# A change to a kernel

A Trainium2 kernel in Tile for eight cores. Each change is traced through the code before it is run; then its result is given, and at the end why.

## The inputs

From the reference program:

~~~python
D_MODEL = 1024
BATCH = 1
SEQ = 512
DEPTH = 4
N_MIXERS = 3
HEAD_DIM = 64
N_HEADS = D_MODEL // HEAD_DIM
Q_BLOCK = 128
NSA_KV_GROUPS = 4
NSA_CMP_LEN = 32
NSA_CMP_STRIDE = 16
NSA_CMP_HIDDEN = 256
NSA_SEL_LEN = 64
NSA_TOP_N = 16
NSA_WINDOW = 512
NSA_IN_DIM = N_HEADS * HEAD_DIM + 6 * NSA_KV_GROUPS * HEAD_DIM + 3 * N_HEADS
SB_IN_DIM = 3 * N_HEADS * HEAD_DIM
SWA_KV_HEADS = 2
SWA_WINDOW = 128
SWA_IN_DIM = (N_HEADS + 2 * SWA_KV_HEADS) * HEAD_DIM
D_FF = 2816
CONV_WIDTH = 3
RMS_EPS = 1e-6
NEG_INF = -1e30
SEL_FORCE = 1e4
N_NSA_LAYERS = (DEPTH + 2) // 3
N_SB_LAYERS = (DEPTH + 1) // 3
N_SWA_LAYERS = DEPTH // 3
kernel_name = "hybrid_nsa_stickbreak_swasink_convffn"
_drawn_inputs = setup_float32
def setup_float32(seed: int = 0) -> dict:
    key = jax.random.key(0)
    ks = jax.random.split(key, 20)
    f32 = jnp.float32
    hd = N_HEADS * HEAD_DIM
    def nrm(k, shape, fan_in):
        return jax.random.normal(k, shape, f32) * fan_in ** -0.5
    return {
        'x': jax.random.normal(ks[0], (BATCH, SEQ, D_MODEL), f32),
        'norm_g': 1.0 + 0.1 * jax.random.normal(ks[1], (DEPTH, 4, D_MODEL), f32),
        'nsa_w_in': nrm(ks[2], (N_NSA_LAYERS, D_MODEL, NSA_IN_DIM), D_MODEL),
        'nsa_cmp_pos': 0.1 * jax.random.normal(ks[3], (N_NSA_LAYERS, 2, NSA_CMP_LEN, HEAD_DIM), f32),
        'nsa_cmp_w1': nrm(ks[4], (N_NSA_LAYERS, 2, NSA_CMP_LEN * HEAD_DIM, NSA_CMP_HIDDEN), NSA_CMP_LEN * HEAD_DIM),
        'nsa_cmp_w2': nrm(ks[5], (N_NSA_LAYERS, 2, NSA_CMP_HIDDEN, HEAD_DIM), NSA_CMP_HIDDEN),
        'nsa_w_out': nrm(ks[6], (N_NSA_LAYERS, hd, D_MODEL), hd),
        'sb_w_in': nrm(ks[7], (N_SB_LAYERS, D_MODEL, SB_IN_DIM), D_MODEL),
        'sb_w_out': nrm(ks[8], (N_SB_LAYERS, hd, D_MODEL), hd),
        'swa_w_in': nrm(ks[9], (N_SWA_LAYERS, D_MODEL, SWA_IN_DIM), D_MODEL),
        'swa_sinks': 0.5 * jax.random.normal(ks[10], (N_SWA_LAYERS, N_HEADS), f32),
        'swa_w_out': nrm(ks[11], (N_SWA_LAYERS, hd, D_MODEL), hd),
        'ffn_w_up': nrm(ks[12], (DEPTH, D_MODEL, 2 * D_FF), D_MODEL),
        'ffn_conv_w': nrm(ks[13], (DEPTH, CONV_WIDTH, 2 * D_FF), CONV_WIDTH),
        'ffn_conv_b': 0.02 * jax.random.normal(ks[14], (DEPTH, 2 * D_FF), f32),
        'ffn_w_down': nrm(ks[15], (DEPTH, D_FF, D_MODEL), D_FF),
    }
def setup_float32(seed=0):
    import zlib
    import numpy as np
    out = dict(_drawn_inputs(seed))
    spreads = {}
    factors = {}
    for name, (base, spread) in spreads.items():
        noise = np.random.default_rng([zlib.crc32(name.encode()), seed]).standard_normal(out[name].shape)
        drawn = base * np.exp(spread * noise) if base else spread * noise
        out[name] = jnp.asarray(drawn.astype(out[name].dtype))
    for name, factor in factors.items():
        out[name] = (out[name] * factor).astype(out[name].dtype)
    return out
def setup_inputs():
    return {k: jnp.asarray(v).astype(jnp.bfloat16) for k, v in setup_float32(0).items()}
~~~

## The kernel

This version passes the check below. Parts that the changes do not touch are left out, as marked.

~~~python
import ml_dtypes
import numpy as np
import concourse.bass as bass
from concourse import mybir
BF = mybir.dt.bfloat16
F32 = mybir.dt.float32
ACTF = mybir.ActivationFunctionType
OP = mybir.AluOpType
AX = mybir.AxisListType
RG = [list(range(8))]
NEG = -1.0e30
D, S, H, DH, FF = 1024, 512, 16, 64, 2816
FC = FF // 8
EPS = 1e-6
JP = [128, 128, 96]
def input_shard_spec():
    return {"x": (None, ("core_a", "core_b", "hbm"), None)}
def _host_tables():
    p = np.arange(128)
    x = np.arange(512)
    ident = np.eye(128, dtype=np.float32)
    pair = (p[:, None] % 64 == p[None, :] % 64).astype(np.float32)
    mdiag = np.where(p[None, :] >= p[:, None], 0.0, NEG)
    mstrict = np.where(p[None, :] > p[:, None], 0.0, NEG)
    mlow = np.where(p[None, :] < p[:, None], 0.0, NEG)
    ntri = np.where(p[:, None] >= p[None, :], -1.0, 0.0)
    n = np.arange(32)
    swap = np.roll(ident, 64, 1)
    bfc = np.concatenate([ident, pair, swap, mstrict, mdiag, mlow, ntri], 1).astype(np.float32)
    slopes = 2.0 ** (-8.0 * np.arange(1, 17) / 16)
    core = np.zeros((8, 128, 1056), np.float32)
    for c in range(8):
        core[c, :, 0:512] = np.where(x[None, :] - 384 <= p[:, None], slopes[2 * c] * (x[None, :] - 384.0), NEG)
        for hh in range(2):
            s = slopes[2 * c + hh]
            y = np.arange(256)
            dist = 128 + p[:, None] - y[None, :]
            w = np.where((dist >= 0) & (dist < 128), s * (y[None, :] - 128.0), NEG)
            core[c, :, 544 + hh * 256:544 + (hh + 1) * 256] = w
            o = 512 + hh * 16
            for j in range(4):
                core[c, :, o + j] = s * (128 * j + p)
                core[c, :, o + 4 + j] = -s * 128 * j
    t = np.arange(512).reshape(4, 128).T
    cb = np.zeros((8, 128, 2, 4, 32), np.float32)
    for c in range(8):
        for hh in range(2):
            s = slopes[2 * c + hh]
            cb[c, :, hh] = np.where(t[:, :, None] >= (16 * n + 31)[None, None, :], s * (16 * n + 31.0)[None, None, :], NEG)
    cb[..., 31] = NEG
    return bfc, core, cb.reshape(8, 128, 256)
def kernel(tc, ins, outs):
    nc = tc.nc
    out = outs[0]
    V, A, P, T, SP = nc.vector, nc.scalar, nc.gpsimd, nc.tensor, nc.sync
    from contextlib import ExitStack
    es = ExitStack()
    with es:
        const = es.enter_context(tc.sbuf_pool(name="const", bufs=1))
        wp = es.enter_context(tc.sbuf_pool(name="wp", bufs=1))
        st = es.enter_context(tc.sbuf_pool(name="st", bufs=1))
        land = es.enter_context(tc.sbuf_pool(name="land", bufs=1))
        psum = es.enter_context(tc.psum_pool(name="psum", bufs=8))
        def ps(shape=None, dt=F32):
            return psum.tile(shape or [128, 512], dt, name="ps", tag="ps")
        def tabset(n):
            A.preload_act_table_set(n)
        es.enter_context(tc.manual_schedule(engines={mybir.EngineType.SP, mybir.EngineType.PE, mybir.EngineType.Pool, mybir.EngineType.DVE,
                                                   mybir.EngineType.Activation}))
        pid = SP.partition_id()
        bfc_h, core_h, cb_h = _host_tables()
        t_bfc = nc.inline_tensor(bfc_h.astype(ml_dtypes.bfloat16), name="t_bfc")
        t_core = nc.inline_tensor(core_h, name="t_core")
        t_cb = nc.inline_tensor(cb_h, name="t_cb")
        xb = const.tile([128, 512], BF, name="xb")
        bfc = const.tile([128, 896], BF, name="bfc")
        P.dma_start(out=bfc[:, 0:384], in_=t_bfc[:, 0:384])
        for hf in range(2):
            A.dma_start(out=xb[hf * 64:(hf + 1) * 64, :], in_=ins["x"][0, :, hf * 512:(hf + 1) * 512])
        def load_g(l, rows=(0, 4), g=None, eng=SP):
            if g is None:
                g = wp.tile([128, 4, 512], BF, name="g", tag="g", bufs=2)
            for hf in range(2):
                src = ins["norm_g"][l, rows[0]:rows[1], hf * 512:(hf + 1) * 512]
                (eng if isinstance(eng, tuple) else (eng, eng))[hf].dma_start(out=g[hf * 64:(hf + 1) * 64, rows[0]:rows[1], :],
                             in_=src.unsqueeze(0).broadcast_to([64, rows[1] - rows[0], 512]))
            return g
        gts = {0: load_g(0, (0, 1), eng=(P, A))}
        tabset("natural_log_exp_and_others")
        ident = bfc[:, 0:128]
        swap = bfc[:, 256:384]
        mstrict = bfc[:, 384:512]
        mdiag = bfc[:, 512:640]
        mband = bfc[:, 512:768]
        ntri = bfc[:, 768:896]
        pair = const.tile([128, 128], F32, name="pair")
        nones = const.tile([128, 512], BF, name="nones")
        V.memset(nones[:], -1.0)
        def warm(n, into=None):
            if n:
                d = ps()[:] if into is None else into
                for _ in range(n):
                    T.matmul(d, lhsT=nones[:, 0:128], rhs=nones[:, 0:d.shape[-1]], start=True, stop=True)
        def wslice(w, c0, n, nm, j=None):
            a = w[j, :, c0] if j is not None else w[:, c0]
            return a.rearrange("(k p) c -> p k c", p=128)
        def load_nsa_in(j):
            w = wp.tile([128, 8, 518], BF, name="w_in", tag="w_in", bufs=1)
            W = ins["nsa_w_in"]
            kv = [1024 + t * 256 + (pid // 2) * 64 for t in range(6)]
            def ld(dst0, src0, n):
                SP.dma_start(out=w[:, :, dst0:dst0 + n],
                             in_=W[j, :, bass.ds(src0, n)].rearrange("(k p) c -> p k c", p=128))
# ... lines 114 to 116 left out
            def inc():
                ld(256, kv[0], 64)
                ld(320, kv[1], 64)
            def late():
                ld(384, kv[3], 64)
                ld(448, kv[5], 64)
                ld(512, 2560 + pid * 6, 6)
            WT["late"] = late
            if j == 0:
                WT["inc"] = inc
            else:
                inc()
            return w
        def load_nsa_cmp(l, what):
            j = 0 if l == 0 else 1
            if what == "pos":
                w1 = w1t
                w2 = wp.tile([128, 2, 2, 64], BF, name="w2", tag="w2", bufs=1)
                pos = wp.tile([32, 128], BF, name="pos", tag="pos", bufs=1)
# ... lines 136 to 138 left out
                for c in range(2):
                    SP.dma_start(out=w2[:, c, :, :], in_=ins["nsa_cmp_w2"][j, c].rearrange("(m p) d -> p m d", p=128))
            else:
                SP.dma_start(out=WT["cmp", l][0][what * 64:(what + 1) * 64, :, :],
                             in_=ins["nsa_cmp_w1"][j, what].rearrange("(l d) h -> d l h", d=64))
        def load_sb_in():
            w = wp.tile([128, 8, 384], BF, name="w_in", tag="w_in", bufs=1)
            for t in range(3):
                SP.dma_start(out=w[:, :, t * 128:(t + 1) * 128],
                             in_=ins["sb_w_in"][0, :, bass.ds(t * 1024 + pid * 128, 128)].rearrange("(k p) c -> p k c", p=128))
            return w
        def load_swa_in():
            w = wp.tile([128, 8, 320], BF, name="w_in", tag="w_in", bufs=1)
            W = ins["swa_w_in"]
            kg = (pid // 4) * 64
            for d0, s0, n in [(128, 1024 + kg, 64), (192, 1024 + kg, 64), (0, pid * 128, 128), (256, 1152 + kg, 64)]:
                SP.dma_start(out=w[:, :, d0:d0 + n], in_=W[0, :, bass.ds(s0, n)].rearrange("(k p) c -> p k c", p=128))
            return w
        def load_wo(W, j):
            w = wp.tile([128, 8, 1024], BF, name="wo", tag="wo", bufs=1)
            SP.dma_start(out=w[:], in_=W[j].rearrange("(k p) c -> p k c", p=128))
            return w
        def load_up(l):
            w = wp.tile([128, 8, 2, FC], BF, name="wup", tag="wup", bufs=1)
            for gv in range(2):
                SP.dma_start(out=w[:, :, gv, :],
                             in_=ins["ffn_w_up"][l, :, bass.ds(gv * FF + pid * FC, FC)].rearrange("(k p) c -> p k c", p=128))
            return w
        def load_down(l, j, r0, r1):
            W = ins["ffn_w_down"][l].rearrange("(r q) c -> q r c", q=FC)
            if r0 == 0:
                WT[j, l] = wp.tile([128, 8, 1024], BF, name=f"wd{j}", tag=f"wd{j}", bufs=1)
            n = JP[j]
            SP.dma_start(out=WT[j, l][0:n, r0:r1, :], in_=W[j * 128:j * 128 + n, r0:r1])
        WT = {}
        w1t = land.tile([128, 32, 256], BF, name="w1t")
        gates_n = [0]
        def gate(src):
            gates_n[0] += 1
            t = const.tile([1, 8], src.dtype, name=f"gate{gates_n[0]}")
            SP.dma_start(out=t[0:1, 0:src.shape[-1]], in_=src)
# ... lines 180 to 209 left out
        FP = {"X": [(0, 0, 6)], "F": [(0, 6, 8), (1, 0, 8)], "G": [(2, 0, 4)], "H": [(2, 4, 8)]}
# ... lines 211 to 222 left out
        def run_plan(seg, l, src):
            if plan[seg, l]:
                gate(src)
                for what, ll in plan[seg, l]:
                    fetch(what, ll)
        fetch("in", 0)
        core = const.tile([128, 1056], F32, name="core")
        cbt = const.tile([128, 2, 4, 32], F32, name="cbt")
        bm1 = const.tile([128, 512], F32, name="bm1")
        bm = [core[:, 0:512], bm1[:]]
        bsw = [core[:, 544 + hh * 256:544 + (hh + 1) * 256] for hh in range(2)]
        col = [core[:, 512 + hh * 16:512 + (hh + 1) * 16] for hh in range(2)]
        cp = const.tile([16, 2, FC], BF, name="cp")
        snk = const.tile([128, 2], BF, name="snk")
        sink = const.tile([128, 2], F32, name="sink")
        cpt = const.tile([128, 2, 3, 16], F32, name="cpt")
        def load_core(c0, c1):
            SP.dma_start(out=core[:, c0:c1], in_=t_core[bass.ds(pid, 1), :, c0:c1].rearrange("o p f -> (o p) f"))
        def load_cp():
            for gv in range(2):
                SP.dma_start(out=cp[0:12, gv, :], in_=ins["ffn_conv_w"][:, :, bass.ds(gv * FF + pid * FC, FC)].rearrange("l k c -> (l k) c"))
                SP.dma_start(out=cp[12:16, gv, :], in_=ins["ffn_conv_b"][:, bass.ds(gv * FF + pid * FC, FC)])
            SP.dma_start(out=snk[:], in_=ins["swa_sinks"][0:1, bass.ds(pid * 2, 2)].broadcast_to([128, 2]))
        def conv_params():
            V.tensor_copy(sink[:], snk[:])
            for gv in range(2):
                for j in range(3):
                    n = JP[j]
                    pt = ps([128, 16], BF)
                    T.transpose(pt[0:n, :], cp[:, gv, j * 128:j * 128 + n], ident[0:16, 0:16])
                    V.tensor_copy(cpt[0:n, gv, j, :], pt[0:n, :])
        ag = [[land.tile([128, 8, 2 * n, 64], BF, name=f"ag{k}_{a}") for a, n in enumerate((1, 1, 2))] for k in range(2)]
        aa = [land.tile([128, 8, 64], BF, name=f"aa{k}") for k in range(2)]
        fa = [[land.tile([128, 8, 64], BF, name=f"fa{k}_{j}") for j in range(3)] for k in range(2)]
# ... lines 257 to 260 left out
        def exchange(dst, src, **kw):
            s = cc.sems[semi[0]]
            semi[0] += 1
            inc = cc.remote_dma_broadcast_einops(dst, src, remote_sem=s, **kw)
            cc.wait_inc(s, inc, acquire=[dst])
        h = st.tile([128, 512], F32, name="h", tag="h", bufs=2)
        P.tensor_copy(h[:], xb[:])
        def small(shape, nm, dt=F32):
            return st.tile(shape, dt, name=nm, tag=nm, bufs=2)
        eps_t = const.tile([128, 1], F32, name="eps_t")
        V.memset(eps_t[:], EPS)
        V.tensor_copy(pair[:], bfc[:, 128:256])
        bmask = const.tile([128, 4], F32, name="bmask")
        nag = [0]
        KK = (0, 4, 1, 5, 2, 6, 3, 7)
        def big(nm):
            return st.tile([128, 512], F32, name=nm, tag="y", bufs=5)
        def rstd_row(v):
            pr = ps([128, 64])
            n = v.shape[-1]
            for a in range(n):
                T.matmul(pr[:], lhsT=v[:, a:a + 1].bitcast(mybir.dt.float32r).to_broadcast([128, 128]),
                         rhs=pair[:, 0:64].bitcast(mybir.dt.float32r), start=(a == 0), stop=(a == n - 1))
            ln = small([128, 64], "ln64")
            A.activation(ln[:], pr[:], ACTF.Ln, bias=eps_t[:], scale=1.0 / D)
            rs = small([128, 64], "rs64")
            A.activation(rs[:], ln[:], ACTF.Exp, scale=-0.5)
            return rs
        def gather(halves, rs, first=False):
# ... lines 290 to 297 left out
            for a in range(3):
                n = (2, 2, 4)[a]
                hs = st.tile([128, 4, 64], BF, name="hs", tag="hs", bufs=6)[:, 0:n, :]
# ... lines 301 to 307 left out
        def first_gather(xb, g_ap):
            warm(6)
            ss, sx = small([128, 1], "shh"), small([128, 1], "sx")
            junk = st.tile([128, 512], BF, name="mxj", tag="mxj", bufs=2)
            sq_half(xb[:, 0:256], sx[:])
            V.tensor_tensor_reduce(junk[:, 0:256], xb[:, 256:512], xb[:, 256:512], 1.0, 0.0, OP.mult, OP.add, ss[:])
            V.tensor_tensor(ss[:], ss[:], sx[:], OP.add)
            hg = st.tile([128, 512], BF, name="hg", tag="hg", bufs=2)
            V.tensor_tensor(hg[:], xb[:], g_ap, OP.mult)
            V.tensor_reduce(bmask[:], ident.rearrange("p (a b) -> p a b", a=4), axis=AX.X, op=OP.max)
            rs = rstd_row(ss)
            return ss, gather([hg[:, 0:256], hg[:, 256:512]], rs, first=True)
        NX = {}
        def prep(h, g_pre):
            hG = st.tile([128, 512], F32, name="hG", tag="hG", bufs=1)
            P.tensor_tensor(hG[:], h[:], g_pre, OP.mult)
            NX["hG"] = hG
        def rstd_col(ss):
            pr = ps([128, 1])
            for a in range(3):
                T.matmul(pr[:], lhsT=pair[:].bitcast(mybir.dt.float32r), rhs=ss[:, a:a + 1].bitcast(mybir.dt.float32r),
                         start=(a == 0), stop=(a == 2))
            ln = small([128, 1], "ln1")
            A.activation(ln[:], pr[:], ACTF.Ln, bias=eps_t[:], scale=1.0 / D)
            rs = small([128, 1], "rs1")
            A.activation(rs[:], ln[:], ACTF.Exp, scale=-0.5)
            return rs
        HALF = [slice(0, 256), slice(256, 512)]
        COLS = [slice(0, 256), slice(256, 384), slice(384, 512)]
        def new_u():
            return [ps([128, c.stop - c.start]) for c in COLS]
        def scale_u(u, ss, ug, g_post, half):
            if half == 0:
                V.tensor_tensor(ug[:, COLS[0]], u[0][:], g_post[:, COLS[0]], OP.mult)
                sq_half(u[0][:], ss[:, 0:1])
                return
            for k in range(2):
                sq_half(u[1 + k][:], ss[:, 1 + k:2 + k])
                b = 2 - k
                V.tensor_tensor(ug[:, COLS[b]], u[b][:], g_post[:, COLS[b]], OP.mult)
        def sq_half(src, dst):
            junk = st.tile([128, 512], BF, name="sqj", tag="sqj", bufs=1)
            A.activation(junk[:, 0:src.shape[-1]], src, ACTF.Square, accum_out=dst)
        def seam(u, h, shh, g_post, g_pre, after, seg):
            hG = NX["hG"]
# ... lines 353 to 356 left out
            junk = st.tile([128, 512], BF, name="mxj", tag="mxj", bufs=2)
# ... lines 358 to 370 left out
            t = st.tile([128, 512], BF, name="hg", tag="hg", bufs=2)
# ... lines 372 to 374 left out
            hn = st.tile([128, 512], F32, name="h", tag="h", bufs=2)
            V.scalar_tensor_tensor(hn[:], ug[:], rs[:], h[:], OP.mult, OP.add)
            shn = small([128, 1], "shh")
            junk = st.tile([128, 512], BF, name="sqj", tag="sqj", bufs=1)
            A.activation(junk[:], hn[:], ACTF.Square, accum_out=shn[:])
            run_plan(*seg, shn[0:1, 0:1])
            after()
            return hn, shn, hb
        def out_mm(u, lhsT, w, rows, r, a, start, stop):
            for hf in range(2):
                c0, c1 = hf * 512 + COLS[a].start, hf * 512 + COLS[a].stop
                T.matmul(u[a][hf * 64:(hf + 1) * 64, :], lhsT=lhsT, rhs=w[0:rows, r, c0:c1], start=start, stop=stop)
        def proj_pairs(hb, specs):
            os_ = [ps() for _ in specs]
            for part in range(2):
                for o, (fn, n) in zip(os_, specs):
                    for kk in range(part * 4, part * 4 + 4):
                        for r0, lhsT in fn(KK[kk]):
                            T.matmul(o[r0:r0 + lhsT.shape[-1], :], lhsT=lhsT, rhs=hb[kk], start=(kk == 0), stop=(kk == 7))
            return os_
        def cols(w, c0, n):
            return (lambda k: [(0, w[:, k, c0:c0 + n])], n)
        def proj_tm(hb, w, c0, n, i, o):
            for kk in range(8):
                for r in range(2):
                    T.matmul(o[r * 64:(r + 1) * 64, :], lhsT=hb[kk][:, 2 * i + r, :], rhs=w[:, KK[kk], c0:c0 + n],
                             start=(kk == 0), stop=(kk == 7))
        WOUT = [13, 13, 13, 13]
        def act_tile(nm, shape, dt=BF, bufs=1):
            return st.tile(shape, dt, name=nm, tag=nm, bufs=bufs)
        def max_cols(Sps, bias, m):
            junk = st.tile([128, 512], BF, name="mxj", tag="mxj", bufs=2)
            n = Sps.shape[-1]
            V.tensor_tensor_reduce(junk[:, 0:n], Sps, bias, 1.0, -1.0e29, OP.add, OP.max, m)
        def out_proj(oT, cnt):
            dst = aa[cnt % 2]
            exchange(dst[:], oT[:], rearrange="R p (S f) -> S p R f", sizes={"f": 64})
            run_plan("X", cnt, oT[0:1, 510:512])
            wo = WT["wo", cnt]
            u = new_u()
            warm(WOUT[cnt], u[0][:])
            for a in range(3):
                for r in range(8):
                    out_mm(u, dst[:, r, :], wo, 128, r, a, r == 0, r == 7)
            return u
        def nsa(hb, w, cnt):
# ... lines 421 to 429 left out
            def proj_c(kks):
                for kk in kks:
                    T.matmul(pc[:], lhsT=w[:, KK[kk], 256:384], rhs=hb[kk], start=(kk == 0), stop=(kk == 7))
            def swap_q():
                pqs = ps()
                T.matmul(pqs[:], lhsT=swap, rhs=qT[:], start=True, stop=True)
                A.copy(qsT[:], pqs[:])
            vv = act_tile("vv", [128, 4, 2, 65])
            V.memset(vv[:, :, :, 64:65], 1.0)
            ge = act_tile("ge", [128, 4, 6], F32)
            def vproj(i2):
                pv = ps([128, 2, 256])
                for i in range(2):
                    proj_tm(hb, w, 384, 134, 2 * i2 + i, pv[:, i, 0:134])
                for i in range(2):
                    A.copy(vv[:, 2 * i2 + i, :, 0:64], pv[:, i, 0:128].rearrange("p (b d) -> p b d", b=2))
                A.activation(ge[:, 2 * i2:2 * i2 + 2, :], pv[:, :, 128:134], ACTF.Exp, scale=-1.0)
            hd = {(0, 1): 0, (0, 2): 1, (1, 1): 1, (1, 2): 0}
            qu = [qT, qsT]
            rows = {1: slice(0, 64), 2: slice(64, 128)}
            NM, PT = {}, {}
            SG = ((3,), (0, 2), (1,))
            PG = ((0,), (1, 3), (2,))
            Mx = [small([128, 2, 4], "m8") for _ in range(2)]
            for un in range(2):
                for b in (1, 2):
                    PT[un, b] = [None] * 4
            def s_grp(un, grp):
                sp_ = {b: ps() for b in (1, 2)}
                off = 0
                for i in grp:
                    n = (i + 1) * 128
                    for b in (1, 2):
                        T.matmul(sp_[b][:, off:off + n], lhsT=qu[un][rows[b], i * 128:(i + 1) * 128], rhs=kT[rows[b], 0:n],
                                 start=True, stop=True)
                    off += n
                off = 0
                for i in grp:
                    n = (i + 1) * 128
                    for b in (1, 2):
                        max_cols(sp_[b][:, off:off + n], bm[hd[un, b]][:, 512 - n:512], Mx[un][:, b - 1, i:i + 1])
                    off += n
            def negmax(un):
                nm = small([128, 2, 4], "nm8", BF)
                for b in (1, 2):
                    V.scalar_tensor_tensor(nm[:, b - 1, :], Mx[un][:, b - 1, :], -1.0, col[hd[un, b]][:, 4:8], OP.mult, OP.add)
                NM[un] = nm
            def p_grp_k(un, grp):
                tp = {b: ps() for b in (1, 2)}
                off = 0
                for j in grp:
                    n = 512 - 128 * j
                    for b in (1, 2):
                        T.matmul(tp[b][:, off:off + n], lhsT=kT[rows[b], j * 128:(j + 1) * 128], rhs=qu[un][rows[b], j * 128:512],
                                 start=(off == 0), stop=False, skip_group_check=True)
                    off += n
                return tp
            def p_grp_m(un, grp, tp):
                nm = NM[un]
                off = 0
                for j in grp:
                    n = 512 - 128 * j
                    for b in (1, 2):
                        T.matmul(tp[b][:, off:off + 128], lhsT=ident, rhs=mdiag, start=False, stop=False, skip_group_check=True)
                    for b in (1, 2):
                        for i in range(j, 4):
                            T.matmul(tp[b][:, off + (i - j) * 128:off + (i - j + 1) * 128],
                                     lhsT=nm[:, b - 1, i:i + 1].to_broadcast([128, 128]), rhs=ident, start=False, stop=True,
                                     skip_group_check=True)
                    off += n
                off = 0
                for j in grp:
                    n = 512 - 128 * j
                    for b in (1, 2):
                        pt = st.tile([128, n], BF, name=f"pt{j}", tag=f"pt{j}", bufs=4)
                        A.activation(pt[:], tp[b][:, off:off + n], ACTF.Exp, bias=col[hd[un, b]][:, j:j + 1])
                        PT[un, b][j] = pt
                    off += n
            hid = act_tile("hid", [128, 2, 2, 32])
            def compress_a():
                pos = WT["cmp", cnt][2]
                posT = act_tile("posT", [128, 32], BF)
                pp = ps([128, 32], BF)
                T.transpose(pp[:], pos[:], ident[0:32, 0:32])
                A.copy(posT[:], pp[:])
                flat = act_tile("flat", [128, 32, 31])
                for lo in range(2):
                    win = cT[:, lo * 16:lo * 16 + 496].rearrange("p (n l) -> p l n", l=16)
                    P.tensor_tensor(flat[:, lo * 16:(lo + 1) * 16, :], win,
                                    posT[:, lo * 16:(lo + 1) * 16].unsqueeze(2).broadcast_to([128, 16, 31]), OP.add)
                return flat
            def compress_b(flat):
                w1 = WT["cmp", cnt][0]
                hid_ps = [ps([128, 2, 32]) for _ in range(2)]
                for m in range(2):
                    for l in range(32):
                        for c in range(2):
                            T.matmul(hid_ps[c][:, m, 0:31], lhsT=w1[c * 64:(c + 1) * 64, l, m * 128:(m + 1) * 128],
                                     rhs=flat[c * 64:(c + 1) * 64, l, :], start=(l == 0), stop=(l == 31))
                he = act_tile("he", [128, 2, 2, 32], F32)
                for c in range(2):
                    A.activation(he[:, c, :, 0:31], hid_ps[c][:, :, 0:31], ACTF.Exp, scale=-1.0)
                A.activation(he[:, :, :, 0:31], he[:, :, :, 0:31], ACTF.Ln, bias=1.0)
                A.activation(he[:, :, :, 0:31], he[:, :, :, 0:31], ACTF.Exp, scale=-1.0)
                for c in range(2):
                    V.tensor_tensor(hid[:, c, :, 0:31], hid_ps[c][:, :, 0:31], he[:, c, :, 0:31], OP.mult)
# ... lines 536 to 539 left out
            def compress_c():
                w2 = WT["cmp", cnt][1]
                pck = ps([64, 32])
                pcv = ps([128, 64])
                for m in range(2):
                    T.matmul(pck[:], lhsT=w2[:, 0, m, :], rhs=hid[:, 0, m, :], start=(m == 0), stop=(m == 1))
                for m in range(2):
                    for i in range(4):
                        T.matmul(pcv[32 * i:32 * i + 32, :], lhsT=hid[:, 1, m, :], rhs=w2[:, 1, m, :], start=(m == 0), stop=(m == 1))
                V.tensor_copy(ckT[:], pck[:])
                V.tensor_tensor(cv[:, :, 0:64], pcv[:].unsqueeze(1).broadcast_to([128, 4, 64]),
                                bmask[:].unsqueeze(2).broadcast_to([128, 4, 64]), OP.mult)
            def cmp_s():
                m = small([128, 2, 4], "mc")
                sp_ = ps([128, 2, 4, 32])
                for hh in range(2):
                    for i in range(4):
                        T.matmul(sp_[:, hh, i, :], lhsT=qu[hh][0:64, i * 128:(i + 1) * 128], rhs=ckT[:], start=True, stop=True)
                sc = small([128, 2, 4, 32], "sc")
                V.tensor_tensor(sc[:], sp_[:], cbt[:], OP.add)
                V.tensor_reduce(m[:], sc[:], axis=AX.X, op=OP.max)
                V.tensor_scalar(m[:], m[:], -1.0e29, None, OP.max)
                V.tensor_tensor(sc[:], sc[:], m[:].unsqueeze(3).broadcast_to([128, 2, 4, 32]), OP.subtract)
                return sc
            def cmp_e(sc):
                pe = act_tile("pe", [128, 2, 128])
                A.activation(pe[:], sc[:].rearrange("p h i n -> p h (i n)"), ACTF.Exp)
                return pe
            def cmp_t(pe):
                pt = ps([128, 2, 128], BF)
                for hh in range(2):
                    T.transpose(pt[:, hh, :], pe[:, hh, :], ident)
                peT = act_tile("peT", [128, 2, 128])
                V.tensor_copy(peT[:], pt[:])
                PT["c"] = peT
            if cnt:
                proj_c(range(3))
                s_grp(0, SG[0])
                proj_c(range(3, 8))
                A.copy(cT[:], pc[:])
                s_grp(0, SG[1])
            else:
                A.mul(bm1[:], core[:, 0:512], 2.0 ** -0.5)
                s_grp(0, SG[0])
                s_grp(0, SG[1])
                proj_c(range(8))
                A.copy(cT[:], pc[:])
            s_grp(0, SG[2])
            swap_q()
            if cnt:
                vproj(0)
            negmax(0)
            flat = compress_a()
            s_grp(1, SG[0])
            s_grp(1, SG[1])
            p_grp_m(0, PG[0], p_grp_k(0, PG[0]))
            s_grp(1, SG[2])
            negmax(1)
            p_grp_m(0, PG[1], p_grp_k(0, PG[1]))
            p_grp_m(0, PG[2], p_grp_k(0, PG[2]))
            compress_b(flat)
            p_grp_m(1, PG[0], p_grp_k(1, PG[0]))
            p_grp_m(1, PG[1], p_grp_k(1, PG[1]))
            compress_c()
            sc = cmp_s()
            if not cnt:
                vproj(0)
            vproj(1)
            P.tensor_scalar(ge[:], ge[:], 1.0, None, OP.add)
            pe = cmp_e(sc)
            oT = act_tile("oT", [128, 512])
            order = {(0, 1): 0, (0, 2): 1, (1, 2): 0, (1, 1): 1}
            gsel = [slice(1, 6, 4), slice(2, 5, 2), slice(0, 4, 3)]
            ons = {}
            def pv_mm(p, i2, w):
                O = ps([128, 2, 2, 65])
                warm(w, O[:].rearrange("p a b c -> p (a b c)"))
                for i in (2 * i2, 2 * i2 + 1):
                    if p < 2:
                        for b in (1, 2):
                            for j in range(i + 1):
                                T.matmul(O[:, i % 2, order[p, b], :], lhsT=PT[p, b][j][:, (i - j) * 128:(i - j + 1) * 128],
                                         rhs=vv[:, j, b - 1, :], start=(j == 0), stop=(j == i))
                    else:
                        for hh in range(2):
                            T.matmul(O[:, i % 2, hh, :], lhsT=PT["c"][:, hh, :], rhs=cv[:, i, :], start=True, stop=True)
                return O
            def pv(*jobs, w=0):
                Os = [pv_mm(*jb, w) for jb in jobs]
                cf = small([128, 2, 2, 2], "cf")
                for k, (p, i2) in enumerate(jobs):
                    V.scalar_tensor_tensor(cf[:, k], Os[k][:, :, :, 64], 1e-30, ge[:, 2 * i2:2 * i2 + 2, gsel[p]], OP.max, OP.mult)
                n = len(jobs)
                V.reciprocal(cf[:, 0:n], cf[:, 0:n])
                for k, jb in enumerate(jobs):
                    on = st.tile([128, 2, 2, 64], BF, name="on", tag="on", bufs=6)
                    if jb[0] == 2:
                        for i in range(2):
                            for o in range(2):
                                A.mul(on[:, i, o, :], Os[k][:, i, o, 0:64], cf[:, k, i, o:o + 1])
                    else:
                        V.tensor_tensor(on[:], Os[k][:, :, :, 0:64], cf[:, k].unsqueeze(3).broadcast_to([128, 2, 2, 64]), OP.mult)
                    ons[jb] = on
            po = [None, None]
            def fin(i2, w):
                po[i2] = ps([128, 2, 128])
                warm(w, po[i2][:].rearrange("p i t -> p (i t)"))
                for i in range(2):
                    for p in (0, 1, 2):
                        T.matmul(po[i2][:, i, :], lhsT=ons[p, i2][:, i].rearrange("p h d -> p (h d)"), rhs=ident,
                                 start=(p == 0), stop=(p == 2))
                A.copy(oT[:, i2 * 256:(i2 + 1) * 256], po[i2][:].rearrange("p i t -> p (i t)"))
            p_grp_m(1, PG[2], p_grp_k(1, PG[2]))
            cmp_t(pe)
            pv((0, 0), (0, 1))
            pv((2, 0), (2, 1))
            pv((1, 0), w=3)
            pv((1, 1), w=1)
            prep(NX["h"], gts[cnt][:, 2, :])
            fin(0, 3)
            fin(1, 2)
            return out_proj(oT, cnt)
        def sb(hb, w, cnt):
            qT = act_tile("qT", [128, 512])
            kT = act_tile("kT", [128, 512])
            pk, pq = proj_pairs(hb, [cols(w, 128, 128), cols(w, 0, 128)])
            V.tensor_copy(kT[:], pk[:])
            for sl in (slice(256, 512), slice(0, 256)):
                A.mul(qT[:, sl], pq[:, sl], 0.125)
            prep(NX["h"], gts[cnt][:, 2, :])
            v = act_tile("v", [128, 4, 128])
            pv = ps([128, 4, 128])
            hr = [slice(0, 64), slice(64, 128)]
            zs = []
            bigs = [[ps() for _ in range(2)] for _ in range(3)]
            for hh in range(2):
                b0, b1, b2 = [bigs[k][hh] for k in range(3)]
                zs.append([b0[:, :], b1[:, 0:384], b2[:, 0:256], b2[:, 256:384]])
            proj_tm(hb, w, 256, 128, 0, pv[:, 0, :])
            for js in ((2, 3), (1,), (0,)):
                for j in js:
                    for hh in range(2):
                        T.matmul(zs[hh][j], lhsT=kT[hr[hh], j * 128:(j + 1) * 128], rhs=qT[hr[hh], j * 128:512],
                                 start=(j < 3), stop=True, skip_group_check=True)
                for j in js:
                    for hh in range(2):
                        T.matmul(zs[hh][j][:, 0:128], lhsT=ident, rhs=mstrict, start=False, stop=True, skip_group_check=True)
            for i in range(1, 4):
                proj_tm(hb, w, 256, 128, i, pv[:, i, :])
            V.tensor_copy(v[:], pv[:])
            sps = {}
            for j in (3, 2, 1, 0):
                for hh in range(2):
                    s_ = st.tile([128, 512 - 128 * j], BF, name=f"pt{j}", tag=f"pt{j}", bufs=4)
                    A.activation(s_[:], zs[hh][j], ACTF.Softplus)
                    sps[hh, j] = s_
            tabset("natural_log_exp_and_others")
            for j in (3, 2, 1, 0):
                for hh in range(2):
                    zt = zs[hh][j]
                    for jj in range(3, j, -1):
                        T.matmul(zt[:, (jj - j) * 128:], lhsT=nones[:, 0:128], rhs=sps[hh, jj][:], start=False, stop=True, skip_group_check=True)
                for hh in range(2):
                    T.matmul(zs[hh][j], lhsT=ntri, rhs=sps[hh, j][:], start=False, stop=True, skip_group_check=True)
            po = [ps([128, 256]) for _ in range(2)]
            oT = act_tile("oT", [128, 512])
            def pv_mm(t2, j, a_, st0, en):
                t0 = max(2 * t2, j)
                for hh in range(2):
                    T.matmul(po[t2][hh * 64:(hh + 1) * 64, (t0 - 2 * t2) * 128:], lhsT=v[:, j, hh * 64:(hh + 1) * 64],
                             rhs=a_[hh][:, (t0 - j) * 128:(2 * t2 + 2 - j) * 128], start=st0, stop=en, skip_group_check=True)
            for j in (2, 3, 1, 0):
                a_ = []
                for hh in range(2):
                    t_ = st.tile([128, 512 - 128 * j], BF, name=f"pt{j}", tag=f"pt{j}", bufs=4)
                    A.activation(t_[:], zs[hh][j], ACTF.Exp)
                    a_.append(t_)
                if j == 2:
                    warm(1, po[1][:])
                pv_mm(1, j, a_, j == 2, j == 0)
                if j == 1:
                    pv_mm(0, 1, a_, True, False)
                if j == 0:
                    A.copy(oT[:, 256:512], po[1][:])
                    pv_mm(0, 0, a_, False, True)
                    V.tensor_copy(oT[:, 0:256], po[0][:])
            return out_proj(oT, cnt)
        def swa(hb, w, cnt):
            qT = act_tile("qT", [128, 512])
# ... lines 729 to 732 left out
            A.mul(qT[:, 256:512], pq[:, 256:512], 0.125)
            prep(NX["h"], gts[cnt][:, 2, :])
            v = act_tile("vS", [128, 4, 65])
            V.memset(v[:, :, 64:65], 1.0)
            pv = ps([128, 4, 64])
            proj_tm(hb, w, 256, 64, 0, pv[:, 0, :])
            hr = [slice(0, 64), slice(64, 128)]
            skt, nsk, ma, nm, es_ = [small([128, 2, 4], n) for n in ("skt", "nsk", "ma8")] + [small([128, 2, 4], "nm8", BF), small([128, 2, 4], "esk")]
            m = small([128, 2, 4], "m8")
            for hh in range(2):
                P.tensor_scalar(skt[:, hh, :], col[hh][:, 0:4], sink[:, hh:hh + 1], None, OP.add)
            P.tensor_scalar(nsk[:], skt[:], -1.0, None, OP.mult)
            for ip in range(2):
                sp_ = [ps([128, 2, 256]) for _ in range(2)]
                x0s = {i: (128 if i == 0 else 0) for i in (2 * ip, 2 * ip + 1)}
                for i, x0 in x0s.items():
                    for hh in range(2):
                        T.matmul(sp_[hh][:, i % 2, x0:256], lhsT=qT[hr[hh], i * 128:(i + 1) * 128], rhs=kT[hr[hh], (i - 1) * 128 + x0:(i + 1) * 128],
                                 start=True, stop=True)
                if ip == 0:
                    proj_tm(hb, w, 256, 64, 1, pv[:, 1, :])
                for i, x0 in x0s.items():
                    for hh in range(2):
                        max_cols(sp_[hh][:, i % 2, x0:256], bsw[hh][:, x0:256], m[:, hh, i:i + 1])
                il = slice(2 * ip, 2 * ip + 2)
                for hh in range(2):
                    V.tensor_tensor(ma[:, hh, il], m[:, hh, il], col[hh][:, 4 + 2 * ip:6 + 2 * ip], OP.subtract)
                V.scalar_tensor_tensor(nm[:, :, il], ma[:, :, il], -1.0, nsk[:, :, il], OP.mult, OP.min)
            V.tensor_tensor(skt[:], skt[:], nm[:], OP.add)
            JB = ((0, 3), (1, 2))
            place = {j: (b, k) for b, js in enumerate(JB) for k, j in enumerate(js)}
            nj = [256, 256, 256, 128]
            tps = [[ps([128, 2, 256]) for _ in range(2)] for _ in JB]
            for b, js in enumerate(JB):
                for k, j in enumerate(js):
                    n = nj[j]
                    for hh in range(2):
                        T.matmul(tps[b][hh][:, k, 0:n], lhsT=kT[hr[hh], j * 128:(j + 1) * 128], rhs=qT[hr[hh], j * 128:j * 128 + n],
                                 start=(k == 0), stop=False, skip_group_check=True)
            for b, js in enumerate(JB):
                for k, j in enumerate(js):
                    for hh in range(2):
                        T.matmul(tps[b][hh][:, k, 0:nj[j]], lhsT=ident, rhs=mband[:, 0:nj[j]], start=False, stop=False, skip_group_check=True)
            PT = {}
            for hh in range(2):
                for k_ in range(4):
                    PT[hh, k_] = st.tile([128, 512 - 128 * (k_ % 2)], BF, name=f"pt{k_ % 2}", tag=f"pt{k_ % 2}", bufs=4)
            def shift(j, i0, i1):
                b, k = place[j]
                for hh in range(2):
                    for i in range(i0, i1):
                        T.matmul(tps[b][hh][:, k, (i - j) * 128:(i - j + 1) * 128], lhsT=nm[:, hh, i:i + 1].to_broadcast([128, 128]),
                                 rhs=ident, start=False, stop=True, skip_group_check=True)
            def expo(j, i0, i1):
                b, k = place[j]
                sl = slice((i0 - j) * 128, (i1 - j) * 128)
                for hh in range(2):
                    A.activation(PT[hh, j][:, sl], tps[b][hh][:, k, sl], ACTF.Exp, bias=col[hh][:, j:j + 1])
            oT = act_tile("oT", [128, 512])
            cf = small([128, 4, 2], "cf4")
            on = st.tile([128, 4, 2, 64], BF, name="onS", tag="onS", bufs=1)
            def pv_mm(O, t0, i, j):
                for hh in range(2):
                    T.matmul(O[:, i - t0, hh, :], lhsT=PT[hh, j][:, (i - j) * 128:(i - j + 1) * 128], rhs=v[:, j, :],
                             start=(i == t0 and hh == 0 and j == max(i - 1, 0)), stop=(j == i), skip_group_check=True)
            def norm(O, t0, n):
                c = cf[:, t0:t0 + n]
                V.tensor_tensor(c, O[:, :, :, 64], es_[:, :, t0:t0 + n].rearrange("p h i -> p i h"), OP.add)
                V.reciprocal(c, c)
            def mult(O, t0, n):
                V.tensor_tensor(on[:, t0:t0 + n], O[:, :, :, 0:64], cf[:, t0:t0 + n].unsqueeze(3).broadcast_to([128, n, 2, 64]), OP.mult)
            def head_t(t0, n, w, copy):
                po = ps([128, n, 128])
                warm(w, po[:].rearrange("p a b -> p (a b)"))
                for k in range(n):
                    T.matmul(po[:, k, :], lhsT=on[:, t0 + k].rearrange("p h d -> p (h d)"), rhs=ident, start=True, stop=True)
                copy(oT[:, t0 * 128:(t0 + n) * 128], po[:].rearrange("p a b -> p (a b)"))
            shift(1, 1, 2)
# ... lines 811 to 813 left out
            for i in range(2, 4):
                proj_tm(hb, w, 256, 64, i, pv[:, i, :])
            V.tensor_copy(v[:, :, 0:64], pv[:])
            A.activation(es_[:], skt[:], ACTF.Exp)
            shift(1, 2, 3)
            shift(2, 2, 4)
# ... lines 820 to 841 left out
            head_t(3, 1, 3, A.copy)
            return out_proj(oT, cnt)
        def ffn(hb, l, wup):
            if l == 0:
                conv_params()
            dsts = fa[l % 2]
            for j in range(3):
# ... lines 849 to 864 left out
                gT = st.tile([128, 512], BF, name="gT", tag="gT", bufs=2)
# ... lines 866 to 881 left out
        tiny = const.tile([1, 2], BF, name="tiny")
# ... lines 883 to 904 left out
        for a in range(2):
            sl = slice(a * 256, (a + 1) * 256)
            ho = st.tile([128, 256], BF, name="ho", tag="ho", bufs=2)
# ... lines 908 to 915 left out
~~~

## The check

Each version is built for the chip and then run in the instruction-level simulator with its race detector on. The run must end, and the outputs must be finite and agree with the reference within bounds. A version can fail by a data race, a semaphore race, a deadlock, NaN or inf, wrong values, a read of memory that it has not written, or a refusal by the build. The simulator fills memory that was never written with NaN and refuses most reads of bytes that still belong to an earlier tile. Tile gives a tile its slot at its first write; tiles of one tag take their slots in the order in which the code first writes them, while other ready work may be reordered; a deadlock over slots is found when the kernel is built.

## Change 1, to the kernel above

~~~diff
--- before.py
+++ after.py
@@ -68,6 +68,7 @@
         es.enter_context(tc.manual_schedule(engines={mybir.EngineType.SP, mybir.EngineType.PE, mybir.EngineType.Pool, mybir.EngineType.DVE,
                                                    mybir.EngineType.Activation}))
         pid = SP.partition_id()
+        zero = P.to_reg(0.0)
         bfc_h, core_h, cb_h = _host_tables()
         t_bfc = nc.inline_tensor(bfc_h.astype(ml_dtypes.bfloat16), name="t_bfc")
         t_core = nc.inline_tensor(core_h, name="t_core")
@@ -402,6 +403,8 @@
         WOUT = [13, 13, 13, 13]
         def act_tile(nm, shape, dt=BF, bufs=1):
             return st.tile(shape, dt, name=nm, tag=nm, bufs=bufs)
+        def pair_tile(j):
+            return st.tile([128, 2, 512 - 128 * j], BF, name=f"pt{j}", tag=f"pt{j}", bufs=2)
         def max_cols(Sps, bias, m):
             junk = st.tile([128, 512], BF, name="mxj", tag="mxj", bufs=2)
             n = Sps.shape[-1]
@@ -490,8 +493,6 @@
                 for j in grp:
                     n = 512 - 128 * j
                     for b in (1, 2):
-                        T.matmul(tp[b][:, off:off + 128], lhsT=ident, rhs=mdiag, start=False, stop=False, skip_group_check=True)
-                    for b in (1, 2):
                         for i in range(j, 4):
                             T.matmul(tp[b][:, off + (i - j) * 128:off + (i - j + 1) * 128],
                                      lhsT=nm[:, b - 1, i:i + 1].to_broadcast([128, 128]), rhs=ident, start=False, stop=True,
@@ -500,10 +501,11 @@
                 off = 0
                 for j in grp:
                     n = 512 - 128 * j
+                    pt = pair_tile(j)
                     for b in (1, 2):
-                        pt = st.tile([128, n], BF, name=f"pt{j}", tag=f"pt{j}", bufs=4)
-                        A.activation(pt[:], tp[b][:, off:off + n], ACTF.Exp, bias=col[hd[un, b]][:, j:j + 1])
-                        PT[un, b][j] = pt
+                        A.activation(pt[:, b - 1, :], tp[b][:, off:off + n], ACTF.Exp, bias=col[hd[un, b]][:, j:j + 1])
+                        PT[un, b][j] = pt[:, b - 1, :]
+                    P.affine_select(pt[:, :, 0:128], pt[:, :, 0:128], [[0, 2], [1, 128]], OP.is_ge, zero, base=0, channel_multiplier=-1)
                     off += n
             hid = act_tile("hid", [128, 2, 2, 32])
             def compress_a():
@@ -689,18 +691,19 @@
             V.tensor_copy(v[:], pv[:])
             sps = {}
             for j in (3, 2, 1, 0):
-                for hh in range(2):
-                    s_ = st.tile([128, 512 - 128 * j], BF, name=f"pt{j}", tag=f"pt{j}", bufs=4)
-                    A.activation(s_[:], zs[hh][j], ACTF.Softplus)
+                pt = pair_tile(j)
+                for hh in range(2):
+                    s_ = pt[:, hh, :]
+                    A.activation(s_, zs[hh][j], ACTF.Softplus)
                     sps[hh, j] = s_
             tabset("natural_log_exp_and_others")
             for j in (3, 2, 1, 0):
                 for hh in range(2):
                     zt = zs[hh][j]
                     for jj in range(3, j, -1):
-                        T.matmul(zt[:, (jj - j) * 128:], lhsT=nones[:, 0:128], rhs=sps[hh, jj][:], start=False, stop=True, skip_group_check=True)
-                for hh in range(2):
-                    T.matmul(zs[hh][j], lhsT=ntri, rhs=sps[hh, j][:], start=False, stop=True, skip_group_check=True)
+                        T.matmul(zt[:, (jj - j) * 128:], lhsT=nones[:, 0:128], rhs=sps[hh, jj], start=False, stop=True, skip_group_check=True)
+                for hh in range(2):
+                    T.matmul(zs[hh][j], lhsT=ntri, rhs=sps[hh, j], start=False, stop=True, skip_group_check=True)
             po = [ps([128, 256]) for _ in range(2)]
             oT = act_tile("oT", [128, 512])
             def pv_mm(t2, j, a_, st0, en):
@@ -710,9 +713,10 @@
                              rhs=a_[hh][:, (t0 - j) * 128:(2 * t2 + 2 - j) * 128], start=st0, stop=en, skip_group_check=True)
             for j in (2, 3, 1, 0):
                 a_ = []
-                for hh in range(2):
-                    t_ = st.tile([128, 512 - 128 * j], BF, name=f"pt{j}", tag=f"pt{j}", bufs=4)
-                    A.activation(t_[:], zs[hh][j], ACTF.Exp)
+                pt = pair_tile(j)
+                for hh in range(2):
+                    t_ = pt[:, hh, :]
+                    A.activation(t_, zs[hh][j], ACTF.Exp)
                     a_.append(t_)
                 if j == 2:
                     warm(1, po[1][:])
@@ -774,9 +778,10 @@
                     for hh in range(2):
                         T.matmul(tps[b][hh][:, k, 0:nj[j]], lhsT=ident, rhs=mband[:, 0:nj[j]], start=False, stop=False, skip_group_check=True)
             PT = {}
-            for hh in range(2):
-                for k_ in range(4):
-                    PT[hh, k_] = st.tile([128, 512 - 128 * (k_ % 2)], BF, name=f"pt{k_ % 2}", tag=f"pt{k_ % 2}", bufs=4)
+            for k_ in range(4):
+                pt = pair_tile(k_ % 2)
+                for hh in range(2):
+                    PT[hh, k_] = pt[:, hh, :]
             def shift(j, i0, i1):
                 b, k = place[j]
                 for hh in range(2):
~~~

### Trace

1. The diff, hunk by hunk.
 - `zero = P.to_reg(0.0)`: a Pool register, used later as fill.
 - `pair_tile(j)`: `[128, 2, 512-128j]` BF, tag `pt{j}`, `bufs=2`, in place of single tiles with `bufs=4`.
 - `p_grp_m`: the `ident`/`mdiag` matmuls into `tp[b]` go.
 - `p_grp_m`: two Exp activations fill the halves of a pair tile, then `P.affine_select` rewrites columns 0:128 of both halves.
 - `sb`: Softplus tiles become halves, and `sps[hh, j]` becomes an access pattern used without `[:]`.
 - `sb`: the Exp tiles become halves.
 - `swa`: `PT[hh, k_]` becomes halves of `pair_tile(k_ % 2)`.

2. Space. The old tag takes 4 × (512-128j) × 2 bytes: 4096 for j=0 and 1024 for j=3. The new tag takes 2 × 2 × (512-128j) × 2 bytes, the same 4096 and 1024. Nothing grows except a register.

3. Slots in nsa. For each j, `p_grp_m(0, ...)` and `p_grp_m(1, ...)` take one pair each. That is two tiles live until `pv` reads them, and `bufs=2` holds both. PG covers j=0, then 1 and 3, then 2, once per `un`. No third tile of a tag is asked for inside one nsa call.

4. Slots in sb. Softplus takes one pair per j in order 3, 2, 1, 0; Exp takes one per j in order 2, 3, 1, 0. Each tag sees two tiles. The first writes wait for the readers in the preceding layer, which end before its output projection. In swa, `k_ % 2` gives tags pt0, pt1, pt0, pt1, two each. The widths are 512 and 384, and `expo` uses at most 256 columns. Does a pair written by hh=0 and then hh=1 wait on itself? Both are ordinary ScalarE writes to one tile, neither needing a later instruction, so no cycle arises.

5. Shapes of the new names. `PT[un, b][j] = pt[:, b - 1, :]` is `[128, n]`; the reader `PT[p, b][j][:, (i - j) * 128:(i - j + 1) * 128]` slices it with i=3, j=0 giving 384:512. `sps[hh, jj]` is `[128, 512-128jj]`; `zt[:, (jj - j) * 128:]` for jj=3, j=0 is 128 columns, and sps has 128. The sb read `a_[hh][:, (t0 - j) * 128:...]` also slices a 2-D pattern. Lines 820 to 841 of swa are left out, so any use of PT there is not settled.

6. Accumulation flags. The removed matmuls had `start=False, stop=False`. For PG[1], j=1 has off=0 with `start=True`, and j=3 has off=384 with `start=False`; `p_grp_k` is unchanged. The shift matmuls still add over every column and carry `stop=True`. The Trainium skill states that a first matmul clears the whole bank's bits, and that first matmul still comes before the others. The group remains closed before Exp.

7. The select's geometry. `lhsT=kT[..., j*128:...]`, so partitions are keys p and columns are queries x. The old mask kept `p[None, :] >= p[:, None]`, meaning x ≥ p. The new value is `0*b + 1*x - p`, kept where `is_ge` zero. p=0 keeps every column; p=64 keeps 64 to 127; p=127 keeps only 127. The two masks agree. The pattern `[[0, 2], [1, 128]]` matches the shape `[128, 2, 128]`.

8. Engine and order. Pool reads and writes SBUF only; it touches no PSUM. It reads what ScalarE wrote, and TensorE in `pv_mm` reads afterwards; these are tile dependencies that Tile tracks. In Pool's order the select for un=0, PG[0] follows compress_a's two adds, and the `ge` add follows the select for un=1, PG[1]. None of those selects needs the `ge` add, so the queue cannot close a cycle. The neighbouring Pool instructions touch flat and ge, while each select touches its own pt, so no core reads what another core has just written. The float register for fill is set before the first use; nothing printed rewrites it.

9. Values between Exp and the select. With the mask gone, how large is the argument for a future key? Block i holds M = max over causal keys of q·k + s(key - 128i), from `slopes[2 * c] * (x[None, :] - 384.0)`. Then nm = -M - s·128i and the bias is s(128j + p). On the diagonal i=j the argument is q·k + s·p - M. Core 0, hh=0 has s = 2^-0.5 = 0.7071. Query x=0, key p=127 gives 0.7071 × 127 = 89.8 plus (q·k - M).

10. Is that above fp32 range? exp overflows past 88.72. For block 0, query 0 has a single causal key, so M = q0·k0. The excess is 1.08 + q0·k127 - q0·k0, and inf results whenever the difference exceeds -1.08. Normalised inputs with fan-in weights give score differences of order one if q carries the usual 1/8; the line scaling q is left out, and a missing scale would only widen the spread. Neighbouring pairs (0,126) and (1,127) give 89.1, and three more pairs give 88.4. Across 4 diagonal blocks, two branches and two nsa layers, some element overflows almost surely. Before the change, `mdiag` added -1e30 there, and the result was 0.

11. Does the inf reach an output? Fill replaces every x < p element before `pv_mm` reads, and causal elements stay at or below about 1. If the select is a true choice, the output stays finite; a multiply by a mask would give NaN. The Trainium skill does not say how this Pool instruction treats an inf. The Exp of core 0, `un` with `hd` = 0, nevertheless stores inf into pt, an inf on the way.

12. Forecast. Masks, slots, shapes and ordering hold. The leading fault is overflow in `A.activation(pt[:, b - 1, :], ...)` on core 0, in the first nsa layer, at keys near 127 and queries near 0 of a block. That inf is expected on every schedule because it depends on data only. The remaining doubt is whether an inf later overwritten by fill counts; if it does not, the select line closes it and the version passes.

Verdict before the run: it produces NaN or inf (chance of passing: 45 in 100).

### Result

The version produced NaN or inf.

~~~text
concourse.bass_interp.WorkerFailure: Worker process crashed during simulation: 1 (exit code 1)
Worker 1 raised bass_rust.NonfiniteError: dt.float32@ps_355_set:[[512, 128], [1, 512]]_acted has 5 nonfinite elements, 0.00762939453125%
~~~

## Trying a fix

Steps 9 to 11 found this. The five nonfinite values of 65536 in `ps_355_set` are Exp results of unmasked future keys, likely from the 512-column `PG[0]` group; Worker 1 need not mean core 1. The shift from `negmax` must leave headroom, for every group.

~~~diff
--- before.py
+++ after.py
@@ -475,4 +475,5 @@
             def negmax(un):
                 nm = small([128, 2, 4], "nm8", BF)
+                V.tensor_scalar(Mx[un][:], Mx[un][:], 32.0, None, OP.add)
                 for b in (1, 2):
                     V.scalar_tensor_tensor(nm[:, b - 1, :], Mx[un][:, b - 1, :], -1.0, col[hd[un, b]][:, 4:8], OP.mult, OP.add)
~~~

Adding 32 to the maximum lowers every Exp argument by 32, so 89.8 becomes 57.8 plus the score difference, far below 88.72. Causal row maxima become about exp(-32), or 1.3e-14, above the 1e-30 floor. Each row's factor, including the bf16 rounding of `nm`, cancels between numerator and denominator. No new tile is taken. The first actual run of `affine_select` is the remaining risk. Chance of passing: 84 in 100.

The patched version was refused by the build.

~~~text
[INTERNAL_ERROR] [NCC_INLA001] Unhandled exception with message: === BIR verification failed ===
Reason: Instruction output is consumed by FP32r matmult I-179 but is not rounded to FP32r
Instruction: I-158
Opcode: TensorCopy
Instruction Source: (TensorCopy: I-158)Source Kernel "test_kernel:timed_kernel"File "kernel.py",line 273
~~~

### A second try, on top of the first

The run does not show the overflow again, but the build stopped it, so the first cause is neither refuted nor proved. `TensorCopy` I-158 at line 273 is, by count, `V.tensor_copy(pair[:], bfc[:, 128:256])`. It writes plain F32, while `rstd_row` and `rstd_col` read `pair` through `bitcast(mybir.dt.float32r)`; I-179 is likely the first of these matmuls. The change touched neither line, so why the refusal shows only now is not explained by the printed code. The `ss` operands have the same form, and some of their writers are left out. Making the consumers plain F32 matmuls therefore covers every producer. The instruction the first patch added is also replaced by an offset in the host table, so that `negmax` again has its former instructions.

~~~diff
--- before.py
+++ after.py
@@ -31,5 +31,5 @@
     core = np.zeros((8, 128, 1056), np.float32)
     for c in range(8):
-        core[c, :, 0:512] = np.where(x[None, :] - 384 <= p[:, None], slopes[2 * c] * (x[None, :] - 384.0), NEG)
+        core[c, :, 0:512] = np.where(x[None, :] - 384 <= p[:, None], slopes[2 * c] * (x[None, :] - 384.0) + 40.0, NEG)
         for hh in range(2):
             s = slopes[2 * c + hh]
@@ -281,6 +281,6 @@
             n = v.shape[-1]
             for a in range(n):
-                T.matmul(pr[:], lhsT=v[:, a:a + 1].bitcast(mybir.dt.float32r).to_broadcast([128, 128]),
-                         rhs=pair[:, 0:64].bitcast(mybir.dt.float32r), start=(a == 0), stop=(a == n - 1))
+                T.matmul(pr[:], lhsT=v[:, a:a + 1].to_broadcast([128, 128]),
+                         rhs=pair[:, 0:64], start=(a == 0), stop=(a == n - 1))
             ln = small([128, 64], "ln64")
             A.activation(ln[:], pr[:], ACTF.Ln, bias=eps_t[:], scale=1.0 / D)
@@ -327,5 +327,5 @@
             pr = ps([128, 1])
             for a in range(3):
-                T.matmul(pr[:], lhsT=pair[:].bitcast(mybir.dt.float32r), rhs=ss[:, a:a + 1].bitcast(mybir.dt.float32r),
+                T.matmul(pr[:], lhsT=pair[:], rhs=ss[:, a:a + 1],
                          start=(a == 0), stop=(a == 2))
             ln = small([128, 1], "ln1")
@@ -475,5 +475,4 @@
             def negmax(un):
                 nm = small([128, 2, 4], "nm8", BF)
-                V.tensor_scalar(Mx[un][:], Mx[un][:], 32.0, None, OP.add)
                 for b in (1, 2):
                     V.scalar_tensor_tensor(nm[:, b - 1, :], Mx[un][:, b - 1, :], -1.0, col[hd[un, b]][:, 4:8], OP.mult, OP.add)
~~~

No printed matmul is FP32r any longer, so the named rule has nothing to refuse. The table raises `Mx` by 40 for `bm[0]` and by 28.3 for `bm1`; the largest bias parts fall to 49.8 and 35.2, and row maxima stay near exp(-40), above 1e-30. The shift cancels in each row. A further refusal, hidden behind the first message, is the main risk. Chance of passing: 66 in 100.

The patched version passed the check.

The run bears out the headroom: with the `bm` tables raised, the select still masks future keys and the check passes, though it was not run on a chip. It does not show which hunk ended the refusal; the plain F32 matmuls were not tested alone. "row maxima stay near exp(-40)" holds for `bm[0]` only; with `bm1` they lie near exp(-28.3). The patch cures the overflow and gives up the FP32r matmuls.

## Why change 1 failed

A row maximum bounds the exponent only for the keys that it covers; the `mdiag` matmuls had put -1e30 on the others in PSUM before Exp. The message supplies the check's rule: the activation's own result must be finite, even where `P.affine_select` overwrites it later. `sb` also has a 512-wide Exp, but its `mstrict` matmuls are unchanged.

A raised maximum is a cure because one factor per query scales `O[..., 64]` and the other columns alike, and the reciprocal removes it as long as the sum stays above 1e-30.

The refusal's rule is in its text: what an FP32r matmul consumes must be written as rounded to FP32r. The kernel before the change passed with the same `pair` lines, so the printed runs do not establish why the first patch met that rule.

On a chip (not run) only the checker objects to the overflow: an infinity in `pt` halts nothing, and the select is written to replace each x < p value with zero before `pv_mm` reads.

The trace in hindsight. The forecast was right, by the real cause. Steps 9 and 10 decided it, and they hold: 0.7071 × 127 = 89.80, and the margin over 88.72 is 1.08.

Step 10 guessed the size of the score differences because the line scaling q is left out. The few non-finite values agree with that guess, and the patched version's headroom of about 39 was enough. Step 5 left open any use of `PT` in the hidden swa lines, and the passing run shows no fault there.

The result settles the doubt of step 12: an infinity that a later select would overwrite does count. The patched version keeps the select and passes, which supports the geometry of step 7. The runs leave open how the select treats an infinity, and which core "Worker 1" is.

To carry over. When a causal mask moves from before an Exp to after it, bound the exponent for the masked positions, position bias included, because the row maximum no longer covers them; this check rejects the infinity even where a later select overwrites it.
